# A change to a kernel

A Trainium2 kernel in Tile. Each change is traced through the code before it is run; then its result is given, and at the end why.

## The inputs

From the reference program:

~~~python
D_MODEL = 1024
BATCH = 1
SEQ = 256
DEPTH = 1
GLA_HEADS = 4
GLA_DK = 32
GLA_DV = 64
GLA_GATE_RANK = 16
GLA_TAU = 16.0
GLA_CHUNK = 64
DIFF_HEADS = 4
DIFF_D = 64
DIFF_QBLOCK = 128
RET_HEADS = 4
RET_DK = 64
RET_DV = 64
RET_CHUNK = 128
T5_BUCKETS = 32
T5_MAX_DIST = 128
N_EXPERTS = 32
TOP_K = 4
D_FF = D_MODEL
SWIGLU_LIMIT = 7.0
SWIGLU_ALPHA = 1.702
MOE_BLOCK = 256
PLE_DIM = 256
DEEPNORM_ALPHA = (2 * DEPTH) ** 0.25
DEEPNORM_BETA = (8 * DEPTH) ** -0.25
LN_EPS = 1e-5
HEAD_NORM_EPS = 1e-5
MIX_WIDTH = GLA_HEADS * GLA_DV + DIFF_HEADS * 2 * DIFF_D + RET_HEADS * RET_DV
IN_SPLITS = (GLA_HEADS * GLA_DK, GLA_HEADS * GLA_DK, GLA_HEADS * GLA_DV, GLA_GATE_RANK, GLA_HEADS * GLA_DV,
             DIFF_HEADS * 2 * DIFF_D, DIFF_HEADS * 2 * DIFF_D, DIFF_HEADS * 2 * DIFF_D,
             RET_HEADS * RET_DK, RET_HEADS * RET_DK, RET_HEADS * RET_DV, RET_HEADS * RET_DV)
IN_WIDTH = sum(IN_SPLITS)
kernel_name = "hymba_gla_diff_retnet_moe_deepnorm"
def setup_inputs(seed: int = 0) -> dict:
    key = jax.random.key(seed)
    ks = jax.random.split(key, 24)
    f32 = jnp.float32
    def nrm(k, shape, scale):
        return jax.random.normal(k, shape, f32) * scale
    return {
        "x": nrm(ks[0], (BATCH, SEQ, D_MODEL), 1.0),
        "p": nrm(ks[1], (DEPTH, BATCH, SEQ, PLE_DIM), 1.0),
        "w_in": nrm(ks[2], (DEPTH, D_MODEL, IN_WIDTH), D_MODEL ** -0.5),
        "w_gla_gate": nrm(ks[3], (DEPTH, GLA_GATE_RANK, GLA_HEADS * GLA_DK), GLA_GATE_RANK ** -0.5),
        "b_gla_gate": nrm(ks[4], (DEPTH, GLA_HEADS * GLA_DK), 0.1),
        "gla_norm_g": 1.0 + nrm(ks[5], (DEPTH, GLA_DV), 0.02),
        "diff_lambda": nrm(ks[6], (DEPTH, 4, DIFF_D), 0.1),
        "diff_norm_g": 1.0 + nrm(ks[7], (DEPTH, 2 * DIFF_D), 0.02),
        "w_out": nrm(ks[8], (DEPTH, MIX_WIDTH, D_MODEL), MIX_WIDTH ** -0.5 * DEEPNORM_BETA),
        "rel_bias": nrm(ks[9], (T5_BUCKETS, DIFF_HEADS), 0.5),
        "ln1_g": 1.0 + nrm(ks[10], (DEPTH, D_MODEL), 0.02),
        "ln1_b": nrm(ks[11], (DEPTH, D_MODEL), 0.02),
        "w_router": nrm(ks[12], (DEPTH, D_MODEL, N_EXPERTS), D_MODEL ** -0.5),
        "b_router": nrm(ks[13], (DEPTH, N_EXPERTS), 0.01),
        "w_gate_up": nrm(ks[14], (DEPTH, N_EXPERTS, D_MODEL, 2 * D_FF), D_MODEL ** -0.5),
        "b_gate_up": nrm(ks[15], (DEPTH, N_EXPERTS, 2 * D_FF), 0.01),
        "w_down": nrm(ks[16], (DEPTH, N_EXPERTS, D_FF, D_MODEL), D_FF ** -0.5 * DEEPNORM_BETA),
        "b_down": nrm(ks[17], (DEPTH, N_EXPERTS, D_MODEL), 0.01),
        "w_ple_gate": nrm(ks[18], (DEPTH, D_MODEL, D_MODEL), D_MODEL ** -0.5),
        "b_ple_gate": nrm(ks[19], (DEPTH, D_MODEL), 0.01),
        "w_ple_proj": nrm(ks[20], (DEPTH, PLE_DIM, D_MODEL), PLE_DIM ** -0.5 * DEEPNORM_BETA),
        "ln2_g": 1.0 + nrm(ks[21], (DEPTH, D_MODEL), 0.02),
        "ln2_b": nrm(ks[22], (DEPTH, D_MODEL), 0.02),
    }
def setup_inputs(seed=0):
    import zlib
    import numpy as np
    out = dict(_drawn_inputs(seed))
    spreads = {}
    factors = {'b_gla_gate': 3.85,
     'gla_norm_g': 6.635,
     'diff_norm_g': 3.616,
     'b_router': 3.117,
     'b_gate_up': 8.0,
     'b_down': 8.0,
     'b_ple_gate': 57.266,
     'ln2_g': 7.544,
     'ln2_b': 7.784}
    for name, (base, spread) in spreads.items():
        noise = np.random.default_rng([zlib.crc32(name.encode()), seed]).standard_normal(out[name].shape)
        drawn = base * np.exp(spread * noise) if base else spread * noise
        out[name] = __import__('jax').numpy.asarray(drawn.astype(out[name].dtype))
    for name, factor in factors.items():
        out[name] = (out[name] * factor).astype(out[name].dtype)
    return out
~~~

## The kernel

This version passes the check below. Parts that the changes do not touch are left out, as marked.

~~~python
import math
from contextlib import nullcontext, ExitStack
import numpy as np
import concourse.bass as bass
import concourse.tile as tile
from concourse import mybir
from concourse._compat import with_exitstack
F32 = mybir.dt.float32
F32R = mybir.dt.float32r
BF16 = mybir.dt.bfloat16
I32 = mybir.dt.int32
U32 = mybir.dt.uint32
AF = mybir.ActivationFunctionType
ALU = mybir.AluOpType
AX = mybir.AxisListType
COMPUTE = (mybir.EngineType.PE, mybir.EngineType.Activation, mybir.EngineType.DVE)
PSUM = bass.MemoryType.PSUM
P = 128
D = 1024
S = 256
NT = S // P
NK = D // P
NE = 32
NSLOT = 64
NOVER = 32
ALPHA = 2.0 ** 0.25
LAM_INIT = 0.2
EPS = 1e-5
NEG = -1.0e30
LEVELS = (256, 128, 64, 32, 16, 8, 4, 2)
RING = 11
NWARM = 30
BIG = 3.0e38
BIAS_AT = 3
LN2_AT = 15
WORDER = (0, 3, 1, 2)
PLE_AT = (9, 10, 11, 12)
GENERAL_AT = 19
NRUN = NE
C_DEC = 0
C_COS = C_DEC + 1024
C_SIN = C_COS + 256
C_HSEL = C_SIN + 256
C_BIG = C_HSEL + 6
C_ID = 0
C_IOTA = C_ID + 128
C_TRI = C_IOTA + 64
C_BUCK = C_TRI + 128
C_SMALL = C_BUCK + 256
R_LN1G = 0
R_LN1B = 8
R_PLEB = 16
R_GLAB = 24
R_GLAG = 25
R_DIFG = 26
R_RELB = 28
R_GLR = 32
R_GG = R_GLR + 256
R_WR = R_GG + 128
R_RBROW = R_WR + 256
R_ALL = R_RBROW + 32
O_GQ, O_GV, O_GO, O_DQ, O_DK, O_DV = 0, 256, 528, 784, 1296, 1808
O_RQ, O_RK, O_RV, O_RG = 2320, 2576, 2832, 3088
ZORDER = (O_GO, O_RG, O_GQ, O_RQ, O_RK, O_GV, O_RV, O_DQ, O_DK, O_DQ + 256, O_DK + 256, O_DV, O_DV + 256)
NATURAL = (O_GV, O_RV, O_DV, O_DV + 256)
def shape_constants():
# ... lines 67 to 78 left out
    c[:, C_COS:C_COS + 256] = np.tile(np.cos(ph), (1, 2)).T
    c[:, C_SIN:C_SIN + 256] = np.tile(np.sin(ph) * sgn, (1, 2)).T
# ... lines 81 to 83 left out
        same = (i[:, None] // b) == (t[None, :] // b)
# ... lines 85 to 140 left out
def kernel_body(ctx, tc, x, xT_in, pT_in, w_in, w_out, diff_lambda, params, bgu_in, w_gate_up,
# ... lines 142 to 144 left out
    cp = ctx.enter_context(tc.tile_pool(name="cp", bufs=1))
    ring = ctx.enter_context(tc.tile_pool(name="ring", bufs=1))
    dram = ctx.enter_context(tc.tile_pool(name="dram", bufs=1, space=bass.MemoryType.DRAM))
    ps = ctx.enter_context(tc.tile_pool(name="ps", bufs=1, space=PSUM))
# ... lines 149 to 152 left out
    def open_slot(dtype=F32, pick=0):
        s = free.pop(pick)
        serial[0] += 1
        t = ring.tile([P, 4096], dtype, name=f"u{serial[0]}", tag=f"slot{s}")
        halves_of[s] = [t, dtype, {0, 1}]
        return s
    def take(key, s, which):
        t, _, rest = halves_of[s]
        rest.difference_update(which)
        where[key] = s, which
        return t[:, 2048 * min(which):2048 * (max(which) + 1)]
    def half_of(dtype):
        return next((s for s, (_, d, rest) in halves_of.items() if len(rest) == 1 and d == dtype), None)
    def give(key):
        s, which = where.pop(key)
        rest = halves_of[s][2]
        rest.update(which)
        if len(rest) == 2:
            halves_of.pop(s)
            free.append(s)
    pending = []
    loaded = {}
    def want(key, fn, dtype=F32, size=1):
        pending.append((key, fn, dtype, size))
    def aside(fn):
        pending.append((None, fn, None, 0))
# ... lines 179 to 191 left out
    def done(key):
        loaded.pop(key)
        give(key)
        pump()
    def temps(*keys, dtype=F32):
        s = open_slot(dtype, -1)
        for n, key in enumerate(keys):
            loaded[key] = take(key, s, (n,))
        return [loaded[key] for key in keys]
    def retake(old, key):
        loaded[key] = loaded.pop(old)
        where[key] = where.pop(old)
        return loaded[key]
    def carve(t, *shapes):
        res, o = [], 0
        for sh in shapes:
            n = int(np.prod(sh))
            v = t[:, o:o + n]
            if len(sh) == 2:
                v = v.rearrange("p (a b) -> p a b", a=sh[0])
            o += n
            res.append(v)
        return res
    def load_cols(c, parts):
        def fn(u):
            n, src = 2048 // parts, w_in[ZORDER.index(c)]
            for i in range(parts):
                nc.sync.dma_start(u[:, i * n:(i + 1) * n], src[:, i * n:(i + 1) * n])
            return u
        return fn
    def load_blocks(src, k):
        def fn(u):
            nc.sync.dma_start(u, src)
            return u.rearrange("p (k c) -> p k c", k=k)
        return fn
    def load_halves(src):
        def fn(u):
            for sl in (slice(0, 1024), slice(1024, 2048)):
                nc.sync.dma_start(u[:, sl], src[:, sl])
            return u.rearrange("p (h c w) -> p c h w", h=2, c=8)
        return fn
    def load_flat(src):
        def fn(u):
            nc.sync.dma_start(u, src)
            return u
        return fn
    def load_bd(u):
        nc.sync.dma_start(u[:NE, :D], b_down[0])
        return u[:NE, :D]
    def load_x(u):
        nc.sync.dma_start(u, x)
        return u.rearrange("p (t d) -> p t d", t=NT)
    def load_ln2(u):
        nc.sync.dma_start(u[0:1, :], ln2)
        return u
    mixer = ExitStack()
    mp = mixer.enter_context(tc.tile_pool(name="mp", bufs=1))
    xT = temps("xT")[0].rearrange("p (k t) -> p k t", k=NK)
    def load_first_cols(u):
        xu = xT.rearrange("p k t -> p (k t)")
        for q in range(4):
            sl = slice(512 * q, 512 * q + 512)
            nc.sync.dma_start(xu[:, sl], xT_in[:, sl])
            nc.sync.dma_start(u[:, sl], w_in[ZORDER.index(O_GO)][:, sl])
        return u
# ... lines 257 to 296 left out
    ci = cp.tile([P, C_TRI], F32, name="ci")
    par = cp.tile([P, R_ALL], F32, name="par")
    bgu = cp.tile([P, 2, 8, NE], F32, name="bgu")
    epsc = cp.tile([P, 1], F32, name="epsc")
    onec = cp.tile([P, 1], F32, name="onec")
    ident = ci[:, C_ID:C_ID + 128]
# ... lines 303 to 311 left out
    A = t1u.rearrange("p (h t c) -> p h t c", h=4, t=2)
    A0, A1 = A[:, :, 0], A[:, :, 1, :P]
    yT = mp.tile([P, 2, S], F32, name="yT")
# ... lines 315 to 325 left out
    sr = mp.tile([P, 4, S], F32, name="sr")
    sq2, rs2 = [sr[:, 0], sr[:, 1]], [sr[:, 2], sr[:, 3]]
    turns = {}
    def turn(views):
        n = turns.get(id(views), 0)
        turns[id(views)] = n + 1
        return views[n % 2]
# ... lines 333 to 337 left out
    aT = [mp.tile([P, 3 * P], F32, name=f"aT{h}") for h in range(4)]
    def load_first():
        nc.sync.dma_start(par, params)
        nc.sync.dma_start(tribuck, small[:, C_TRI:])
        nc.sync.dma_start(ci, small[:, :C_TRI])
    def load_second():
        nc.sync.dma_start(lfb, bass.AP(tensor=diff_lambda.tensor, offset=diff_lambda.offset, ap=[[0, P], [1, 256]]))
        nc.sync.dma_start(ct[:, :C_BIG], big)
        nc.sync.dma_start(lmask, lmask_in)
    def load_third():
        nc.sync.dma_start(bgu, bgu_in.rearrange("p (m n e) -> p m n e", m=2, n=8))
    pump()
    def keep_warm(n, warm, n_cols=512):
        pwm = ps.tile([P, 512], F32, name="pwm", tag="s", bufs=4)
        for _ in range(n):
            nc.tensor.matmul(pwm[:, :n_cols], warm, warm[:, None, :].to_broadcast([P, n_cols // P, P]), start=True, stop=True)
# ... lines 354 to 358 left out
        sl = slice(2 * h, 2 * h + 2)
        nc.scalar.copy(xh[:, sl, :], xT[:, sl, :])
        nc.vector.tensor_tensor(xl[:, sl, :], xT[:, sl, :], xh[:, sl, :].bitcast(F32), op=ALU.subtract)
    def ps_z(name):
        return ps.tile([P, 512], F32, name=name, tag="z", bufs=4)
    def ps_s(name):
        return ps.tile([P, 512], F32, name=name, tag="s", bufs=4)
    nsplit = [0]
    def split(half):
        w = whl[nsplit[0] % 4]
        nsplit[0] += 1
        a = half.shape[1]
        wh, wl = (w[:, i].rearrange("p (a b) -> p a b", a=a) for i in range(2))
        nc.scalar.copy(wh, half)
        nc.vector.tensor_tensor(wl, half, wh.bitcast(F32), op=ALU.subtract)
        return wh, wl
    def z_transposed(c):
        u = loaded["z", c].rearrange("p (j k c) -> p j k c", j=2, k=NK)
        pz = ps_z("pzt").rearrange("p (j t) -> p j t", j=2)
        parts = [split(u[:, j]) for j in range(2)]
        done(("z", c))
        for j, (wh, wl) in enumerate(parts):
            for k in range(NK):
                nc.tensor.matmul(pz[:, j, :], wh[:, k, :], xh[:, k, :], start=k == 0, stop=False)
                nc.tensor.matmul(pz[:, j, :], wh[:, k, :], xl[:, k, :], start=False, stop=False)
            for k in range(NK):
                nc.tensor.matmul(pz[:, j, :], wl[:, k, :], xh[:, k, :], start=False, stop=k == NK - 1)
        return pz
# ... lines 387 to 400 left out
    def z_unsplit(c):
        u = loaded["z", c].rearrange("p (k c) -> p k c", k=NK)
        pz = [ps_z("pzu")[:, :S] for _ in range(2)]
        for k in range(NK):
            for j in range(2):
                nc.tensor.matmul(pz[j], u[:, k, j * P:(j + 1) * P], xT[:, k, :], start=k == 0, stop=k == NK - 1)
        done(("z", c))
        return pz
    def silu_gate(g, pz):
        e = turn(s2)
        for j in range(2):
            nc.scalar.activation(e[:, j, :], pz[j], AF.Sigmoid)
            nc.vector.tensor_tensor(g[:, j, :], pz[j], e[:, j, :], op=ALU.mult)
# ... lines 414 to 427 left out
    tri = mp.tile([P, P], BF16, name="tri")
# ... lines 429 to 432 left out
    bdram = dram.tile([4, 512], F32, name="bdram")
# ... lines 434 to 452 left out
    nc.vector.tensor_tensor_scan(cumG, onec.to_broadcast([P, S]), lx, 0.0, op0=ALU.mult, op1=ALU.add)
# ... lines 454 to 460 left out
    dgs = mp.tile([P, NT * 4], F32, name="dgs")
# ... lines 462 to 498 left out
    ls = mp.tile([P, 2], F32, name="ls")
# ... lines 500 to 502 left out
    nlam = mp.tile([P, 1], F32, name="nlam")
    nc.vector.tensor_tensor(nlam, ls[:, 1:2], ls[:, 0:1], op=ALU.subtract)
    nc.vector.tensor_scalar(nlam, nlam, LAM_INIT, None, op0=ALU.subtract)
    difg = mp.tile([P, 1], F32, name="difg")
    nc.vector.tensor_scalar(difg, par[:, R_DIFG:R_DIFG + 1], 1.0 - LAM_INIT, None, op0=ALU.mult)
    mix = {}
    def mixed(key, old, units):
        u = retake(old, key).rearrange("p (i a k t) -> p i a k t", i=2, a=2, k=2)
        for n, i in enumerate(units):
            mix[i] = u[:, n, 0], u[:, n, 1]
    def split_mixed(i):
        v = (gog, dout[:, 0:2], dout[:, 2:4], rgg)[i]
        mh, ml = mix[i]
        ins = nc.scalar.copy(mh, v)
        nc.vector.tensor_tensor(ml, v, mh.bitcast(F32), op=ALU.subtract)
        return ins
    s3.append(t5u[:, 1536:2048].rearrange("p (m t) -> p m t", m=2))
    turns["s3"] = 0
    def turn3():
        n = turns["s3"]
        turns["s3"] = n + 1
        return s3[n % 3]
    dS, dp = {}, {}
    def diff_start(h, qz, kz):
        q, kt = qp[h % 2], a1s[:, h % 2]
        nc.scalar.activation(q, qz, AF.Copy, scale=0.125)
        nc.scalar.copy(kt, kz)
        pS = dS[h] = [ps_s("pS") for _ in range(2)]
        for t in range(NT):
            nk = (t + 1) * P
            for m in range(2):
                r = slice(m * 64, (m + 1) * 64)
                nc.tensor.matmul(pS[m][:, t * P:t * P + nk], q[r, t * P:(t + 1) * P], kt[r, :nk], start=True, stop=True)
    def diff_softmax(h, t):
# ... lines 537 to 540 left out
        mx = mp.tile([P, 2], F32, name="mx", tag="mx", bufs=4)
        nc.vector.tensor_reduce(mx, s[:, :, :nk], axis=AX.X, op=ALU.max, negate=True)
        sm = mp.tile([P, 2], F32, name="sm", tag="sm", bufs=4)
# ... lines 544 to 552 left out
    def diff_turn(h, t):
        s = dp.pop((h, t))
        pat = ps_s("pat")
        n = (t + 1) * P
        for b in range(t + 1):
            nc.tensor.transpose(pat[:, b * P:(b + 1) * P], s[:, 0, b * P:(b + 1) * P], ident)
        nc.scalar.copy(aT[h][:, t * P:t * P + n], pat[:, :n])
# ... lines 560 to 563 left out
    def rotate(pz, o):
        nc.vector.stream_shuffle(sw, pz, swap)
        t1 = turn(on2)
        nc.vector.tensor_tensor(t1, pz, cosT, op=ALU.mult)
        nc.vector.tensor_tensor(sw, sw, sinT, op=ALU.mult)
        nc.vector.tensor_tensor(o, t1, sw, op=ALU.add)
    blk64 = mp.tile([P, P], F32, name="blk64")
# ... lines 571 to 573 left out
    blk128 = mp.tile([P, P], F32, name="blk128")
    nc.gpsimd.memset(blk128, 1.0 / 128.0)
    def head_norm(o, po, blk, gcol):
        sq, rs = turn(sq2), turn(rs2)
        nc.scalar.activation(sq, po, AF.Square)
        pm = ps_s("pm")
        nc.tensor.matmul(pm[:, :S], blk, sq, start=True, stop=True)
        nc.scalar.activation(rs, pm[:, :S], AF.Ln, bias=epsc)
        nc.scalar.activation(rs, rs, AF.Exp, scale=-0.5)
        o = rs if o is None else o
        nc.vector.scalar_tensor_tensor(o, po, gcol, rs, op0=ALU.mult, op1=ALU.mult)
        return o
    def diff_out(*heads):
        pos = {}
        for h in heads:
            a = aT[h].rearrange("p (a b) -> p a b", a=3)
            po = pos[h] = ps_s("po")
            nc.tensor.matmul(po[:, :S], dvs[:, 0, h * P:(h + 1) * P], a[:, 0:2, :], start=True, stop=False)
            nc.tensor.matmul(po[:, P:S], dvs[:, 1, h * P:(h + 1) * P], a[:, 2, :], start=False, stop=True)
        for h in heads:
            head_norm(dout[:, h, :], pos[h][:, :S], blk128, difg)
    def pair_out(v, a0, a1, pr, gcol, gate):
        po = ps_s("po")
        for j in range(2):
            h = 2 * pr + j
            nc.tensor.matmul(po[j * 64:(j + 1) * 64, :S], v[:, 0, h * 64:(h + 1) * 64], a0[:, j, :],
                             start=True, stop=False)
            nc.tensor.matmul(po[j * 64:(j + 1) * 64, P:S], v[:, 1, h * 64:(h + 1) * 64], a1[:, j, :],
                             start=False, stop=True)
        o = head_norm(None, po[:, :S], blk64, gcol)
        nc.vector.tensor_tensor(gate[:, pr, :], gate[:, pr, :], o, op=ALU.mult)
# ... lines 605 to 609 left out
    a1s = mp.tile([P, 2, 2 * P], F32, name="a1s")
# ... lines 611 to 638 left out
    rbr = mp.tile([1, NE], F32, name="rbr")
# ... lines 640 to 643 left out
    wsum = mp.tile([P, NE], F32, name="wsum")
# ... lines 645 to 647 left out
    rsc = mp.tile([P, 2, NE], F32, name="rsc")
# ... lines 649 to 701 left out
        for nb in range(2):
            pw[t, nb] = ps_z("pw")
    def project(t, nb, i, kk_, first, last):
        wh, wl = parts[i][kk_]
        mh, ml = mix[i]
        sl = slice(nb * 512, (nb + 1) * 512)
        tk = slice(t * P, (t + 1) * P)
        nc.tensor.matmul(pw[t, nb], mh[:, kk_, tk], wh[:, 0, sl], start=first, stop=False)
        nc.tensor.matmul(pw[t, nb], ml[:, kk_, tk], wh[:, 0, sl], start=False, stop=False)
        nc.tensor.matmul(pw[t, nb], mh[:, kk_, tk], wl[:, 0, sl], start=False, stop=last)
    def layer_norm_scale(st, pool):
        mv = pool.tile([P, 2], F32, name="mv", tag="mv", bufs=2)
        nc.vector.bn_aggr(mv, st.rearrange("p a b -> p (a b)"))
        nc.scalar.activation(mv[:, 1:2], mv[:, 1:2], AF.Ln, bias=epsc)
        nc.scalar.activation(mv[:, 1:2], mv[:, 1:2], AF.Exp, scale=-0.5)
        return mv
    ones = mp.tile([P, P], BF16, name="ones")
    nc.gpsimd.memset(ones, 1.0)
    G = cp.tile([P, NT, NE], F32, name="G")
    posm = cp.tile([P, NT, NE], F32, name="posm")
    cnt = cp.tile([1, NE + 1], I32, name="cnt")
    lg = cp.tile([P, NT, NE + 4], F32, name="lg")
    m8 = cp.tile([P, NT, 8], F32, name="m8")
    mb = cp.tile([P, NT, NE], BF16, name="mb")
    nc.gpsimd.memset(lg[:, :, NE:], BIG)
    xnh = cp.tile([P, NT, D], F32R, name="xnh")
    xnl = cp.tile([P, NT, D], F32R, name="xnl")
    identr = cp.tile([P, P], F32R, name="identr")
    nc.scalar.copy(identr, ident)
    def residual(t, nb):
        sl = slice(nb * 512, (nb + 1) * 512)
        nc.vector.scalar_tensor_tensor(xs[:, t, sl], xs[:, t, sl], ALPHA, pw[t, nb], op0=ALU.mult, op1=ALU.add)
        nc.vector.bn_stats(st[t][:, nb, :], xs[:, t, sl])
    xnT = {}
    halves = (sr[:, 0:2], sr[:, 2:4], a1s, yT)
    def turn_half(t, nb):
        pt = ps_z("ptx").rearrange("p (k c) -> p k c", k=4)
        v = halves[2 * t + nb].rearrange("p a (b c) -> p (a b) c", b=2)
        for k in range(4):
            tr = nc.tensor.transpose(pt[:, k, :], xs[:, t, (4 * nb + k) * P:(4 * nb + k + 1) * P], ident)
        ev = nc.vector.tensor_copy(v, pt) if t and nb else nc.scalar.copy(v, pt)
        xnT[t, nb] = v
        return tr, ev
    def logits(t, nb):
        tk = slice(t * P, (t + 1) * P)
        for k in range(4):
            nc.tensor.matmul(plt[t][k * NE:(k + 1) * NE, :P], wrt[:, 4 * nb + k, :], xnT[t, nb][:, k, :],
                             start=nb == 0, stop=nb == 1)
        if nb:
            (nc.vector.tensor_copy if t else nc.scalar.copy)(lgT[:, tk], plt[t][:, :P])
    def choose(t):
# ... lines 753 to 760 left out
        rep = mp.tile([P, NE + 4], F32, name="rep", tag="rep", bufs=2)
# ... lines 762 to 764 left out
    def normalise(t, mv):
        nmr = mp.tile([P, 1], F32, name="nmr", tag="nmr", bufs=2)
        nc.vector.scalar_tensor_tensor(nmr, mv[:, 0:1], -1.0, mv[:, 1:2], op0=ALU.mult, op1=ALU.mult)
        for nb in range(2):
            sl = slice(nb * 512, (nb + 1) * 512)
            nc.scalar.activation(xs[:, t, sl], xs[:, t, sl], AF.Identity, scale=mv[:, 1:2], bias=nmr)
# ... lines 771 to 792 left out
    st = [mp.tile([P, 2, 6], F32, name=f"st1{t}") for t in range(NT)]
# ... lines 794 to 797 left out
        for nb in range(2):
# ... lines 799 to 802 left out
        for nb in range(2):
# ... lines 804 to 818 left out
    xn = xs
    nc.tensor.matmul(ppos[:, 0:NE], tri, mb[:, 0, :], start=True, stop=True)
    nc.tensor.matmul(ppos[:, NE:2 * NE], ones, mb[:, 0, :], start=True, stop=False)
    nc.tensor.matmul(ppos[:, NE:2 * NE], tri, mb[:, 1, :], start=False, stop=True)
    nc.vector.scalar_tensor_tensor(posm.rearrange("p t e -> p (t e)"), ppos, 1.0, mb.rearrange("p t e -> p (t e)"),
                                   op0=ALU.add, op1=ALU.mult)
    nc.tensor.matmul(pcn, ones, mb[:, 0, :], start=True, stop=False)
    nc.tensor.matmul(pcn, ones, mb[:, 1, :], start=False, stop=True)
    keep_warm(NWARM, ident[:, 0:64].bitcast(BF16), 256)
    def gates():
        nc.vector.tensor_copy(cnt[:, :NE], pcn[0:1])
        nc.vector.tensor_reduce(cnt[:, NE:], pcn[0:1], axis=AX.X, op=ALU.max)
        nm = cp.tile([P, NT], F32, name="nm")
        ex = cp.tile([P, NT, NE], F32, name="ex")
        sx = cp.tile([P, NT], F32, name="sx")
# ... lines 834 to 836 left out
        nc.vector.tensor_tensor(ex, ex, mb, op=ALU.mult)
        nc.vector.tensor_reduce(sx, ex, axis=AX.X, op=ALU.add)
        nc.vector.reciprocal(sx, sx)
        nc.vector.tensor_tensor(G, ex, sx[:, :, None].to_broadcast([P, NT, NE]), op=ALU.mult)
    if "G" in dbg:
        nc.gpsimd.dma_start(dbg["posm"], posm)
    mixer.close()
    ep = ctx.enter_context(tc.tile_pool(name="ep", bufs=1))
    rm = {}
    placed = [None]
    xe = ep.tile([P, NK, 4 * NSLOT], F32, name="xe")
    def bind(e):
        if e == 2:
            rm["yh"], rm["yl"] = carve(loaded["out"], (D,), (D,))
            return
        if e == 1:
            rm["yacc"] = loaded["acc"].rearrange("p (t d) -> p t d", t=NT)
            nc.gpsimd.memset(loaded["acc"], 0.0)
            return
        rm["gs"], *rm["act"] = carve(loaded["act"], (2, 512), (8, NSLOT), (8, NSLOT))
        rm["g"], rm["sg"], rm["y"] = carve(loaded["swi"], (8, NSLOT), (8, NSLOT), (D,))
        rm["yo"], rm["CTo"], rm["Po"] = carve(loaded["swi"], (256,), (S,), (NT, 4 * NOVER))
    def onehot(o, pos, eng=nc.vector):
        for t in range(NT):
            eng.tensor_scalar(o[:, t], iota[:, :o.shape[-1]], pos[:, t:t + 1], None, op0=ALU.is_equal)
    def affine_evac(o, pg, k, on_vector=0):
        gcol, bcol = par[:, R_LN1G + k:R_LN1G + k + 1], par[:, R_LN1B + k:R_LN1B + k + 1]
        if on_vector:
            nc.vector.tensor_scalar(o, pg, gcol, bcol, op0=ALU.mult, op1=ALU.add)
        else:
            nc.scalar.activation(o, pg, AF.Identity, scale=gcol, bias=bcol)
    def affine_transposed():
        x1T = loaded["x1T"].rearrange("p (k t) -> p k t", k=NK)
        for t in range(NT):
            for q in range(2):
                pt = ps_s("ptx")
                for k in range(4):
                    ch = slice((4 * q + k) * P, (4 * q + k + 1) * P)
                    for n, v in enumerate((xnh, xnl)):
                        nc.tensor.matmul(pt[:, k * P:(k + 1) * P], v[:, t, ch], identr, start=n == 0, stop=n == 1)
                for k in range(4):
                    affine_evac(x1T[:, 4 * q + k, t * P:(t + 1) * P], pt[:, k * P:(k + 1) * P], 4 * q + k, k % 2)
        return x1T
    def group(e):
        return 0 if e < 2 else 1 + (e - 2) // 4
    def first_of(g):
        return 0 if g == 0 else 4 * g - 2
    def size_of(g):
        return min(4, NRUN - first_of(g)) if g else 2
    def onehots(g):
        n = size_of(g)
        Pm = ep.tile([P, NT, n, NSLOT], F32R, name="Pm", tag="Pm", bufs=1)
        sh = [P, NT, n, NSLOT]
        placed[0] = nc.vector.tensor_tensor(Pm, iota[:, None, None, :NSLOT].to_broadcast(sh),
                                            posm[:, :, first_of(g):first_of(g) + n, None].to_broadcast(sh),
                                            op=ALU.is_equal)
        return Pm
    def gather(g, Pm):
        n = size_of(g) * NSLOT
        w = 4 if g == 0 else 2
        for q in range(NK // w):
            pg = ps_s("pgx").rearrange("p (k s) -> p k s", k=w)
            for j in range(w):
                ch = slice((w * q + j) * P, (w * q + j + 1) * P)
                for t in range(NT):
                    hot = Pm[:, t].rearrange("p e s -> p (e s)")
                    if g == 0:
                        nc.tensor.matmul(pg[:, j, :n], xn[:, t, ch], hot.bitcast(F32), start=t == 0, stop=t == NT - 1)
                        continue
                    for i, v in enumerate((xnh, xnl)):
                        nc.tensor.matmul(pg[:, j, :n], v[:, t, ch], hot, start=t + i == 0, stop=t + i == NT)
            for j in range(w):
                affine_evac(xe[:, w * q + j, :n], pg[:, j, :n], w * q + j, j % 2)
    def split_stream():
        for t in range(NT):
            nc.scalar.copy(xnh[:, t], xn[:, t])
            nc.vector.tensor_tensor(xnl[:, t], xn[:, t], xnh[:, t].bitcast(F32), op=ALU.subtract)
        done("xs")
    def gather_gates(g, Pm):
        o = 2 * g - first_of(group(2 * g))
        Cm = ep.tile([P, NT, 2, NSLOT], F32, name="Cm", tag="Cm", bufs=1)
        nc.vector.tensor_tensor(Cm, Pm[:, :, o:o + 2].bitcast(F32),
                                G[:, :, 2 * g:2 * g + 2, None].to_broadcast([P, NT, 2, NSLOT]), op=ALU.mult)
        pct = ps_s("pct")
        for t in range(NT):
            nc.tensor.transpose(pct[:, t * P:(t + 1) * P], Cm[:, t].rearrange("p e s -> p (e s)"), ident)
        if 2 * g + 2 == NRUN:
            CT = ep.tile([P, S], F32, name="CT")
            nc.vector.tensor_copy(CT, pct[:, :S])
            return CT
        PT = ep.tile([P, S], F32R, name="PT", tag="PT", bufs=2)
        gate = ep.tile([P, 1], F32, name="gate", tag="gate", bufs=2)
        nc.vector.tensor_scalar(PT, pct[:, :S], 0.0, None, op0=ALU.is_gt)
        nc.vector.tensor_reduce(gate, pct[:, :S], axis=AX.X, op=ALU.add)
        return PT, gate
    def swiglu(act, g, sg, pg, pu, bgu, e):
        sh = list(act.shape)
        bg, bu = (bgu[:, m, :, e:e + 1].to_broadcast(sh) for m in range(2))
        nc.vector.tensor_tensor(g, pg, bg, op=ALU.add)
        nc.vector.tensor_scalar(g, g, 7.0, None, op0=ALU.min)
        nc.scalar.activation(sg, g, AF.Sigmoid, scale=1.702)
        nc.vector.tensor_tensor(act, pu, bu, op=ALU.add)
        nc.vector.tensor_scalar(act, act, 7.0, -7.0, op0=ALU.min, op1=ALU.max)
        nc.vector.scalar_tensor_tensor(act, act, 1.0, g, op0=ALU.add, op1=ALU.mult)
        nc.vector.tensor_tensor(act, act, sg, op=ALU.mult)
    def weigh(gate, y):
        yh, yl = rm["yh"], rm["yl"]
        for nb in range(2):
            sl = slice(nb * 512, (nb + 1) * 512)
            nc.scalar.activation(yh[:, sl], y[:, sl], AF.Copy, scale=gate)
            nc.vector.scalar_tensor_tensor(yl[:, sl], y[:, sl], gate, yh[:, sl].bitcast(F32),
                                           op0=ALU.mult, op1=ALU.subtract)
        return yh, yl
    def combine_pair(PT, ys):
        yacc = rm["yacc"]
        for t in range(NT):
            for nb in range(2):
                sl = slice(nb * 512, (nb + 1) * 512)
                pcb = ps_s("pcb")
                for i, v in enumerate(ys):
                    nc.tensor.matmul(pcb, PT[:, t * P:(t + 1) * P], v[:, sl], start=i == 0, stop=i == 1)
                nc.vector.tensor_tensor(yacc[:, t, sl], yacc[:, t, sl], pcb, op=ALU.add)
    def expert_up(e, pgu=None, ks=range(NK)):
        c0 = (e - first_of(group(e))) * NSLOT
        pgu = pgu or [ps_z("pgu") for _ in range(2)]
        for k in ks:
            w = loaded["gu", e, k // 2][:, k % 2 * 2048:(k % 2 + 1) * 2048]
            for b in range(2):
                for hf in range(2):
                    nc.tensor.matmul(pgu[b][hf * 64:(hf + 1) * 64, :], xe[:, k, c0:c0 + NSLOT],
                                     w[:, b * 1024 + hf * 512:b * 1024 + (hf + 1) * 512],
                                     start=k == 0, stop=k == NK - 1)
            if k % 2:
                done(("gu", e, k // 2))
        return pgu
    def expert_evac(pgu):
        gs = rm["gs"]
        nc.scalar.copy(gs[:, 0, :], pgu[0])
        nc.vector.tensor_copy(gs[:, 1, :], pgu[1])
    def expert_act(e):
        gs = rm["gs"]
        pT = [ps_s("ptg"), ps_s("ptu")]
        for m in range(2):
            for j in range(2):
                for b in range(2):
                    n = (j * 2 + b) * 128
                    nc.tensor.transpose(pT[m][:, n:n + 128], gs[:, b, j * 256 + m:j * 256 + m + 255:2], ident)
        act = rm["act"][e % 2]
        v = [q.rearrange("p (n s) -> p n s", n=8) for q in pT]
        swiglu(act, rm["g"], rm["sg"], v[0], v[1], bgu, e)
        return act
    def expert_down(e, act, y):
        py = ps_s("py")
        for f in range(8):
            blk, j = f // 2, f % 2
            w = loaded["dn", e, f // 4]
            for nb in range(2):
                nc.tensor.matmul(py[nb * 64:(nb + 1) * 64, :], act[:, j * 4 + blk, :],
                                 w[:, f % 4, nb * 512:(nb + 1) * 512], start=f == 0, stop=f == 7)
            if f % 4 == 3:
                done(("dn", e, f // 4))
        r = (e % 2) * 64
        nc.scalar.copy(y[r:r + 64, 0:512], py[0:64, :])
        nc.vector.tensor_copy(y[r:r + 64, 512:1024], py[64:128, :])
    def over_onehot(pos, tag="Pr"):
        Po = ep.tile([P, NT, NOVER], F32R, name=tag, tag=tag)
        onehot(Po, pos)
        return Po
    def over_gather(Po):
        px = ps_s("pox").rearrange("p (k s) -> p k s", s=64)
        for k in range(NK):
            for t in range(NT):
                for i, v in enumerate((xnh, xnl)):
                    nc.tensor.matmul(px[:, k, :NOVER], v[:, t, k * P:(k + 1) * P], Po[:, t, :],
                                     start=t + i == 0, stop=t + i == NT)
        xo = ep.tile([P, NK, NOVER], F32, name="xo", tag="xo")
        for k in range(NK):
            affine_evac(xo[:, k, :], px[:, k, :NOVER], k)
        return xo
    def over_scatter(pos, gate):
        Po = rm["Po"].rearrange("p t (q s) -> p t q s", q=4)
        for t in range(NT):
            nc.vector.tensor_scalar(Po[:, t], iota[:, None, :NOVER].to_broadcast([P, 4, NOVER]), pos[:, t:t + 1],
                                    gate[:, t:t + 1], op0=ALU.is_equal, op1=ALU.mult)
        pct = ps_s("poc")
        for t in range(NT):
            nc.tensor.transpose(pct[:, t * P:(t + 1) * P], Po[:, t].rearrange("p q s -> p (q s)"), ident)
        CTo = rm["CTo"]
        nc.vector.tensor_copy(CTo, pct[:, :S])
        return CTo
    def over_up(pgu, xo, weight, ks):
        for k in ks:
            for b in range(4):
                nc.tensor.matmul(pgu[b * 32:(b + 1) * 32, :], xo[:, k, :], weight(k, b),
                                 start=k == 0, stop=k == NK - 1, tile_position=(0, b * 32))
    def over_act(act, pgu, bgu, e):
        gs = ep.tile([P, 512], F32, name="gso", tag="gso")
        nc.scalar.copy(gs, pgu)
        pT = ps_s("pto")
        for m in range(2):
            for j in range(2):
                n = (m * 2 + j) * 128
                nc.tensor.transpose(pT[:, n:n + 128], gs[:, j * 256 + m:j * 256 + m + 255:2], ident)
        v = pT.rearrange("p (m n s) -> p m n s", m=2, n=8)
        go, sgo = (ep.tile([P, 8, NOVER], F32, name=n, tag=n) for n in ("go", "sgo"))
        swiglu(act, go, sgo, v[:, 0], v[:, 1], bgu, e)
    def over_down(act, weight, CTo):
        py = ps_s("pyo")
        for f in range(8):
            blk, j = f // 2, f % 2
            for q in range(4):
                nc.tensor.matmul(py[q * 32:(q + 1) * 32, :256], act[:, j * 4 + blk, :], weight(f, q),
                                 start=f == 0, stop=f == 7, tile_position=(0, q * 32))
        yo = rm["yo"]
        nc.scalar.copy(yo, py[:, :256])
        yacc = rm["yacc"]
        pcb = [ps_s("pcbo").rearrange("p (t c) -> p t c", t=NT) for _ in range(4)]
        for t in range(NT):
            for q in range(4):
                r = slice(q * 32, (q + 1) * 32)
                nc.tensor.matmul(pcb[q][:, t], CTo[r, t * P:(t + 1) * P], yo[r], start=True, stop=True,
                                 tile_position=(q * 32, 0))
        for q in range(4):
            sl = slice(q * 256, (q + 1) * 256)
            nc.vector.tensor_tensor(yacc[:, :, sl], yacc[:, :, sl], pcb[q], op=ALU.add)
    def gu_part(e):
        return lambda k, b: loaded["gu", e, k // 2][:, k % 2 * 2048 + b * 512:k % 2 * 2048 + (b + 1) * 512]
    def dn_part(e):
        if e == NRUN - 1:
            return lambda f, q: (loaded["dn", e, q][:, f] if q > 1 else
                                 loaded["dn", e, 0][:, f, q * 256:(q + 1) * 256])
        return lambda f, q: loaded["dn", e, f // 4][:, f % 4, q * 256:(q + 1) * 256]
    def over_pos(e):
        po = ep.tile([P, NT], F32, name="opos", tag="opos", bufs=3)
        nc.vector.tensor_scalar(po, posm[:, :, e], float(NSLOT), None, op0=ALU.subtract)
        return po
    def load_count(c, engines=mybir.ALL_ENGINES):
        ins, vals = nc.values_load_multi_w_load_instructions(
            c, engines=engines, min_val=0, max_val=S,
            skip_runtime_bounds_check_because="a sum of 256 zeros and ones")
        for i in ins:
            tc.keep_in_program_order(i)
        return vals[0]
    def general():
        n_max = load_count(cnt[0:1, NE:NE + 1])
        with tc.If(n_max > NSLOT + NOVER):
            gp = ep.tile([P, 2, NT, NE], F32, name="gp")
# ... lines 1084 to 1086 left out
            gc = ep.tile([1, NE], I32, name="gc")
# ... lines 1088 to 1091 left out
            with tc.For_i(0, NRUN, 1) as ie:
                n = load_count(gc[0:1, 0:1])
                pos = ep.tile([P, NT], F32, name="opos", tag="opos", bufs=3)
                nc.vector.tensor_copy(pos, gp[:, 0, :, 0])
                with tc.If(n > NSLOT + NOVER):
                    with tc.For_i(0, (n - (NSLOT + 1)) // NOVER, 1):
                        def up(k, b):
                            w = wst[b % 2]
                            nc.gpsimd.dma_start(w, w_gate_up[bass.ds(ie, 1), k // 2, :, k % 2 * 2048 + b * 512:
                                                           k % 2 * 2048 + (b + 1) * 512].squeeze(0))
                            return w
                        def down(f, q):
                            w = wst[q % 2][:, :256]
                            nc.gpsimd.dma_start(w, w_down[bass.ds(ie, 1), f // 4, :,
                                                        (f % 4) * 1024 + q * 256:(f % 4) * 1024 + (q + 1) * 256].squeeze(0))
                            return w
                        acto = ep.tile([P, 8, NOVER], F32, name="acto", tag="acto", bufs=2)
# ... lines 1109 to 1111 left out
                        over_down(acto, down, over_scatter(pos, gp[:, 1, :, 0]))
                        nc.vector.tensor_scalar(pos, pos, float(NOVER), None, op0=ALU.subtract)
                for tl in (gp, gb):
                    v = tl.rearrange("p a b e -> p (a b) e")
# ... lines 1116 to 1118 left out
                ti = ep.tile([1, NE], I32, name="gti")
                nc.vector.tensor_copy(ti, gc)
                nc.vector.tensor_copy(gc[:, :NE - 1], ti[:, 1:])
    def load_pT(u):
        pT, w0, w1, sg = carve(u, (2, S), (2, 256), (2, 256), (2, S))
        nc.sync.dma_start(pT.rearrange("p k t -> p (k t)"), pT_in)
        return pT, (w0, w1), sg
    def load_proj(i):
        nc.sync.dma_start(loaded["plt"][1][i % 2].rearrange("p k c -> p (k c)"), w_ple_proj[i])
    def ple(i, x1T):
# ... lines 1129 to 1133 left out
        for j in range(2):
            sl = slice(j * P, (j + 1) * P)
            for k in range(NK):
                nc.tensor.matmul(pg[:, j, :], w[:, k, sl], x1T[:, k, :], start=k == 0, stop=k == NK - 1)
# ... lines 1138 to 1141 left out
        nc.vector.tensor_tensor(sg, sg, pj, op=ALU.mult)
        nc.vector.scalar_tensor_tensor(sg, x1T[:, 2 * i:2 * i + 2, :], ALPHA, sg, op0=ALU.mult, op1=ALU.add)
    def ple_add(i):
        sg = loaded["plt"][2]
        pt = ps_s("plet").rearrange("p (t c) -> p t c", t=NT)
        for t in range(NT):
            for j in range(2):
                nc.tensor.transpose(pt[:, t, j * P:(j + 1) * P], sg[:, j, t * P:(t + 1) * P], ident)
        ysl = rm["yacc"][:, :, i * 256:(i + 1) * 256]
        nc.vector.tensor_tensor(ysl, ysl, pt, op=ALU.add)
    def output_bias():
        bd, yacc = loaded["bd"], rm["yacc"]
        GT = ep.tile([NE, S], F32, name="GT", tag="xo")
        pgt = ps_s("pgt")
        for t in range(NT):
            nc.tensor.transpose(pgt[:NE, t * P:(t + 1) * P], G[:, t, :], ident)
        nc.vector.tensor_copy(GT, pgt[:NE, :S])
        for t in range(NT):
            for nb in range(2):
                sl = slice(nb * 512, (nb + 1) * 512)
                pb = ps_s("pbd")
                nc.tensor.matmul(pb, GT[:, t * P:(t + 1) * P], bd[:, sl], start=True, stop=True)
                nc.vector.tensor_tensor(yacc[:, t, sl], yacc[:, t, sl], pb, op=ALU.add)
        done("bd")
    def broadcast_ln2():
        u = loaded["ln2"]
        ones2 = ep.tile([1, P], F32, name="ones2", tag="xo")
        nc.vector.memset(ones2, 1.0)
        for q in range(4):
            sl = slice(q * 512, (q + 1) * 512)
            pl = ps_s("pl2")
            nc.tensor.matmul(pl, ones2, u[0:1, sl], start=True, stop=True)
            nc.scalar.copy(u[:, sl], pl)
    y = None
    hot = onehots(0)
    gather(0, hot)
    n_of, gates_of = {}, {}
    gs_of, act_of, ov_of = {}, {}, {}
    weighed = None
    def count(e):
        n_of[e] = load_count(cnt[0:1, e:e + 1], COMPUTE)
# ... lines 1183 to 1191 left out
    for e in range(NRUN + 1):
        if e < NRUN:
            acto = ep.tile([P, 8, NOVER], F32, name="acto", tag="acto", bufs=2)
            pgo = ps_z("pgo")
            with tc.If(n_of[e] > NSLOT):
                xo = over_gather(hot_o)
                over_up(pgo, xo, gu_part(e), range(NK // 2))
            ov_of[e] = (ov_of[e], acto)
            gs_of[e] = expert_up(e, None, range(2 if e == 1 else NK // 2))
        if e + 1 < NRUN:
            count(e + 1)
            ov_of[e + 1] = over_pos(e + 1)
            hot_o = over_onehot(ov_of[e + 1])
        if e == 1:
            act_of[0] = expert_act(0)
        if e < NRUN and e % 2 == 0:
            gates_of[e // 2] = gather_gates(e // 2, hot)
        if weighed:
            combine_pair(*weighed)
            weighed = None
        if embedded is not None:
# ... lines 1213 to 1215 left out
            embedded = None
        if e < NRUN:
            with tc.If(n_of[e] > NSLOT):
                over_up(pgo, xo, gu_part(e), range(NK // 2, NK))
                over_act(acto, pgo, bgu, e)
        if e == BIAS_AT:
            output_bias()
        if e < NRUN:
            expert_up(e, gs_of[e], range(2 if e == 1 else NK // 2, NK))
        if e < 3:
            bind(e)
        if e == 0:
            expert_evac(gs_of.pop(e))
            split_stream()
        if e + 1 < NRUN and group(e + 1) != group(e):
            hot = onehots(group(e + 1))
            gather(group(e + 1), hot)
        if e >= 1:
            pos, acto = ov_of.pop(e - 1)
            with tc.If(n_of.pop(e - 1) > NSLOT):
                over_down(acto, dn_part(e - 1), over_scatter(pos, G[:, :, e - 1]))
        if e == NRUN - 1:
            expert_evac(gs_of.pop(e))
            act_of[e] = expert_act(e)
            tc.keep_in_program_order(nc.scalar.preload_act_table_set("natural_log_exp_and_others"))
        if e == GENERAL_AT:
            general()
        if e == LN2_AT + 1:
            broadcast_ln2()
        if e >= 1:
            f = e - 1
            if f % 2 == 0:
                y = rm["y"]
            if f == NRUN - 1:
                break
            expert_down(f, act_of.pop(f), y)
        if 0 < e < NRUN - 1:
            expert_evac(gs_of.pop(e))
            act_of[e] = expert_act(e)
        if e >= 1 and f % 2 == 1:
            PT, gate = gates_of.pop(f // 2)
            weighed = PT, weigh(gate, y)
        if e in PLE_AT:
            i = PLE_AT.index(e)
            if i == 0:
                x1T = affine_transposed()
            ple(i, x1T)
            embedded = i
            if i == 3:
                done("x1T")
    f = NRUN - 1
    act = act_of.pop(f)
    l2t = loaded["ln2"].rearrange("p (a d) -> p a d", a=2)
    yacc = rm["yacc"]
    CTl = gates_of.pop(f // 2)
    blocks = [(0, 512), (512, 256), (768, 128), (896, 128)]
    stt = [ep.tile([P, len(blocks), 6], F32, name=f"st{t}") for t in range(NT)]
    def last_down(c0, n):
        h = n // 2
        py = ps_z("pyl")
        for c in range(8):
            blk, j = c // 2, c % 2
            w = loaded["dn", f, c0 // 256][:, c]
            w = w[:, c0 % 256 // P] if n == P else w
            for hf in range(2):
                nc.tensor.matmul(py[hf * 64:(hf + 1) * 64, :h], act[:, j * 4 + blk, :], w[:, hf * h:(hf + 1) * h],
                                 start=c == 0, stop=c == 7)
        nc.scalar.copy(y[64:128, c0:c0 + h], py[0:64, :h])
        nc.vector.tensor_copy(y[64:128, c0 + h:c0 + n], py[64:128, :h])
    def last_combine(i, c0, n):
        sl = slice(c0, c0 + n)
        pcb = [ps_s("pcbl") for _ in range(NT)]
        for t in range(NT):
            nc.tensor.matmul(pcb[t][:, :n], CTl[:, t * P:(t + 1) * P], y[:, sl], start=True, stop=True)
            nc.vector.tensor_tensor(yacc[:, t, sl], yacc[:, t, sl], pcb[t][:, :n], op=ALU.add)
            nc.vector.bn_stats(stt[t][:, i, :], yacc[:, t, sl])
    last_down(*blocks[0])
    for i, (c0, n) in enumerate(blocks):
        if i + 1 < len(blocks):
            last_down(*blocks[i + 1])
        last_combine(i, c0, n)
    mvs = [layer_norm_scale(stt[t], ep) for t in range(NT)]
    for t in range(NT):
        for nb in range(2):
            sl = slice(nb * 512, (nb + 1) * 512)
            nc.vector.scalar_tensor_tensor(yacc[:, t, sl], yacc[:, t, sl], mvs[t][:, 0:1], l2t[:, 0, sl],
                                           op0=ALU.subtract, op1=ALU.mult)
            nc.vector.scalar_tensor_tensor(yacc[:, t, sl], yacc[:, t, sl], mvs[t][:, 1:2], l2t[:, 1, sl],
                                           op0=ALU.mult, op1=ALU.add)
            nc.sync.dma_start(out[0, t * P:(t + 1) * P, sl], yacc[:, t, sl])
_INS = ['x', 'p', 'w_in', 'w_gla_gate', 'b_gla_gate', 'gla_norm_g', 'diff_lambda', 'diff_norm_g',
        'w_out', 'rel_bias', 'ln1_g', 'ln1_b', 'w_router', 'b_router', 'w_gate_up', 'b_gate_up',
        'w_down', 'b_down', 'w_ple_gate', 'b_ple_gate', 'w_ple_proj', 'ln2_g', 'ln2_b']
def kernel(**inputs):
    import concourse.bacc as bacc
    from concourse.bass_utils import run_bass_kernel_spmd
    nc = bacc.Bacc("TRN2", target_bir_lowering=False, num_devices=1, dynamic_dma_scratch_size=1024)
    arrays, args = {}, []
    for name, a in lay_out(inputs).items():
        a = np.ascontiguousarray(a)
        arrays[f"in_{name}_dram"] = a
        args.append(nc.dram_tensor(f"in_{name}_dram", a.shape, mybir.dt.from_np(a.dtype),
                                   kind="ExternalInput").ap())
    o = nc.dram_tensor("out_0_dram", (1, S, D), F32, kind="ExternalOutput").ap()
    with tile.TileContext(nc) as tc:
        kernel_body(tc, *args, o)
    r = run_bass_kernel_spmd(nc, [arrays], core_ids=[0])
    return r.results[0]["out_0_dram"]
~~~

## The check

Each version is built for the chip and then run in the instruction-level simulator with its race detector on. The run must end, and the outputs must be finite and agree with the reference within bounds. A version can fail by a data race, a semaphore race, a deadlock, NaN or inf, wrong values, a read of memory that it has not written, or a refusal by the build. The simulator fills memory that was never written with NaN and refuses most reads of bytes that still belong to an earlier tile. Tile gives a tile its slot at its first write; tiles of one tag take their slots in the order in which the code first writes them, while other ready work may be reordered; a deadlock over slots is found when the kernel is built.

## Change 1, to the kernel above

~~~diff
--- before.py
+++ after.py
@@ -921,9 +921,15 @@
         for t in range(NT):
             nc.tensor.transpose(pct[:, t * P:(t + 1) * P], Cm[:, t].rearrange("p e s -> p (e s)"), ident)
         if 2 * g + 2 == NRUN:
-            CT = ep.tile([P, S], F32, name="CT")
+            CT, CTd = ep.tile([P, S], F32, name="CT"), ep.tile([P, S], F32, name="CTd", tag="PT", bufs=2)
             nc.vector.tensor_copy(CT, pct[:, :S])
-            return CT
+            Cd = ep.tile([P, NT, 2, NSLOT], F32, name="Cm", tag="Cm", bufs=1)
+            nc.vector.tensor_copy(Cd, Cm[:, :, 1:].to_broadcast([P, NT, 2, NSLOT]))
+            pct = ps_s("pct")
+            for t in range(NT):
+                nc.tensor.transpose(pct[:, t * P:(t + 1) * P], Cd[:, t].rearrange("p e s -> p (e s)"), ident)
+            nc.vector.tensor_copy(CTd, pct[:, :S])
+            return CT, CTd
         PT = ep.tile([P, S], F32R, name="PT", tag="PT", bufs=2)
         gate = ep.tile([P, 1], F32, name="gate", tag="gate", bufs=2)
         nc.vector.tensor_scalar(PT, pct[:, :S], 0.0, None, op0=ALU.is_gt)
@@ -1249,6 +1255,14 @@
             if f == NRUN - 1:
                 break
             expert_down(f, act_of.pop(f), y)
+            if f == NRUN - 2:
+                CTl = gates_of.pop(f // 2)
+                for t in range(NT):
+                    for nb in range(2):
+                        sl = slice(nb * 512, (nb + 1) * 512)
+                        pcb = ps_s("pcb")
+                        nc.tensor.matmul(pcb, CTl[0][0:64, t * P:(t + 1) * P], y[0:64, sl], start=True, stop=True)
+                        nc.vector.tensor_tensor(rm["yacc"][:, t, sl], rm["yacc"][:, t, sl], pcb, op=ALU.add)
         if 0 < e < NRUN - 1:
             expert_evac(gs_of.pop(e))
             act_of[e] = expert_act(e)
@@ -1267,7 +1281,8 @@
     act = act_of.pop(f)
     l2t = loaded["ln2"].rearrange("p (a d) -> p a d", a=2)
     yacc = rm["yacc"]
-    CTl = gates_of.pop(f // 2)
+    CTd = CTl[1]
+    ybs = rm["y"][:, 512:]
     blocks = [(0, 512), (512, 256), (768, 128), (896, 128)]
     stt = [ep.tile([P, len(blocks), 6], F32, name=f"st{t}") for t in range(NT)]
     def last_down(c0, n):
@@ -1280,26 +1295,32 @@
             for hf in range(2):
                 nc.tensor.matmul(py[hf * 64:(hf + 1) * 64, :h], act[:, j * 4 + blk, :], w[:, hf * h:(hf + 1) * h],
                                  start=c == 0, stop=c == 7)
-        nc.scalar.copy(y[64:128, c0:c0 + h], py[0:64, :h])
-        nc.vector.tensor_copy(y[64:128, c0 + h:c0 + n], py[64:128, :h])
-    def last_combine(i, c0, n):
-        sl = slice(c0, c0 + n)
-        pcb = [ps_s("pcbl") for _ in range(NT)]
-        for t in range(NT):
-            nc.tensor.matmul(pcb[t][:, :n], CTl[:, t * P:(t + 1) * P], y[:, sl], start=True, stop=True)
-            nc.vector.tensor_tensor(yacc[:, t, sl], yacc[:, t, sl], pcb[t][:, :n], op=ALU.add)
-            nc.vector.bn_stats(stt[t][:, i, :], yacc[:, t, sl])
-    last_down(*blocks[0])
+        yb = ybs[:, c0 // 2:c0 // 2 + h]
+        nc.scalar.copy(yb, py[:, :h])
+        return yb
+    def last_combine(i, c0, n, yb):
+        h = n // 2
+        pcb = [ps_s("pcbl")[:, :n].rearrange("p (t c) -> p t c", t=NT) for _ in range(2)]
+        for t in range(NT):
+            for hf in range(2):
+                r = slice(hf * 64, (hf + 1) * 64)
+                nc.tensor.matmul(pcb[hf][:, t], CTd[r, t * P:(t + 1) * P], yb[r], start=True, stop=True)
+        for hf in range(2):
+            sl = slice(c0 + hf * h, c0 + (hf + 1) * h)
+            nc.vector.tensor_tensor(yacc[:, :, sl], yacc[:, :, sl], pcb[hf], op=ALU.add)
+        for t in range(NT):
+            nc.vector.bn_stats(stt[t][:, i, :], yacc[:, t, c0:c0 + n])
+    yb = last_down(*blocks[0])
     for i, (c0, n) in enumerate(blocks):
-        if i + 1 < len(blocks):
-            last_down(*blocks[i + 1])
-        last_combine(i, c0, n)
+        nxt = last_down(*blocks[i + 1]) if i + 1 < len(blocks) else None
+        last_combine(i, c0, n, yb)
+        yb = nxt
     mvs = [layer_norm_scale(stt[t], ep) for t in range(NT)]
     for t in range(NT):
+        nc.vector.scalar_tensor_tensor(yacc[:, t], yacc[:, t], mvs[t][:, 0:1], l2t[:, 0],
+                                       op0=ALU.subtract, op1=ALU.mult)
         for nb in range(2):
             sl = slice(nb * 512, (nb + 1) * 512)
-            nc.vector.scalar_tensor_tensor(yacc[:, t, sl], yacc[:, t, sl], mvs[t][:, 0:1], l2t[:, 0, sl],
-                                           op0=ALU.subtract, op1=ALU.mult)
             nc.vector.scalar_tensor_tensor(yacc[:, t, sl], yacc[:, t, sl], mvs[t][:, 1:2], l2t[:, 1, sl],
                                            op0=ALU.mult, op1=ALU.add)
             nc.sync.dma_start(out[0, t * P:(t + 1) * P, sl], yacc[:, t, sl])
~~~

### Trace

**Step 1. The hunks in order.**
- Hunk 1, `gather_gates`, last pair only: adds `CTd` (tag "PT", bufs 2, F32 [P, 256]) and `Cd` (name and tag "Cm", bufs=1, F32 [P, 2, 2, 64]). It adds a copy from `Cm` to `Cd`, a second "s" bank `pct`, two transposes and one evacuation. The return becomes a pair.
- Hunk 2, main loop at f = 30: pops the last gates and adds expert 30's part into `yacc` through four "s" banks, each a K = 64 matmul.
- Hunk 3, tail: `CTd = CTl[1]`, `ybs` is columns 512 to 1023 of `rm["y"]`.
- Hunk 4, `last_down` and `last_combine`: one ScalarE copy of `py[:, :h]` on 128 partitions. The combine uses row halves, two banks `pcbl` per block, and `CTd` in place of `CT`.
- Hunk 5, final norm: the first `scalar_tensor_tensor` runs over 1024 columns at once.

**Step 2. When the new branch runs.** `2 * g + 2 == NRUN` with NRUN = 32 gives g = 15, called at e = 30 (`e < NRUN and e % 2 == 0`). group(30) = 1 + 28 // 4 = 8, and first_of(8) = 30, so o = 0 and size_of(8) = 2. `Pm` is [P, 2, 2, 64], and `Pm[:, :, 0:2]` covers experts 30 and 31. The call for g = 15 is always traced, since it sits in a plain Python loop outside any `tc.If`.

**Step 3. Shapes of the copy.** `Cm[:, :, 1:]` is [P, 2, 1, 64], broadcast to [P, 2, 2, 64], with a step of 0 in dim 2. Source and destination are both in SBUF on VectorE with the partition in dim 0. The intent is that both 64-row halves of `CTd` hold expert 31's gates. As an operand this is legal.

**Step 4. Where does `Cd` live?** The lines are:
`Cm = ep.tile([P, NT, 2, NSLOT], F32, name="Cm", tag="Cm", bufs=1)` and
`Cd = ep.tile([P, NT, 2, NSLOT], F32, name="Cm", tag="Cm", bufs=1)`.
Both belong to pool `ep` under tag "Cm", which has one slot of 1024 bytes per partition.

By hand, slot 0 of "Cm":
- g = 0: `Cm` takes slot 0 at its `tensor_tensor`. Two transposes read it, and it is released after them.
- g = 7, a middle trip: the same; the previous `Cm` has only its two transposes as readers, so the new multiply waits for those and proceeds. The multiply reads `Pm` and `G`, not the old `Cm`.
- g = 15: the multiply takes slot 0 for this `Cm`. The two transposes into the first `pct` read it. Then comes `nc.vector.tensor_copy(Cd, Cm[:, :, 1:]...)`, the first write of `Cd` and also a read of `Cm`.

Question: can the copy get its slot? `Cd` receives a slot at its first write, which is the copy. The only slot is held by `Cm`. A tile's release depends on all its accessors, and the copy is an accessor of `Cm`. So the release of `Cm` waits for the copy, and the copy waits for the release of `Cm`. No other slot of the tag exists and no order of other ready work changes this; the copy depends on itself. This is a slot deadlock, found at the build.

Could `Cd` be only a second handle on the same tile because the name is repeated? Every g repeats name "Cm", and each call is a new tile sharing the slot of its tag, so the repeated name does not make it an alias.

**Step 5. `CTd` under tag "PT".** Two slots. `PT` for g = 13 is written at e = 26 and its last reader is `combine_pair` at e = 28. `PT` for g = 14 is written at e = 28 and read at e = 30 in `combine_pair`, traced after `gather_gates(15)`. `CTd` reuses the slot of g = 13, whose readers all come earlier, while g = 14 keeps the other. F32 against F32R has equal size. No cycle arises here; the trouble is confined to "Cm".

**Step 6. PSUM in `gather_gates`.** The second `pct` is another tile of tag "s" with four buffers. The first is read by `tensor_copy(CT, ...)`, traced earlier, so it can be released. Each transpose is a complete write of its own columns. This place is sound.

**Step 7. Hunk 2.** At e = 31, f = 30: `y = rm["y"]` is set since 30 is even, and `expert_down(30)` writes rows 0 to 63. `gates_of.pop(15)` finds the entry from e = 30. `CTl[0][0:64]` and `y[0:64]` share start partition 0; rows 0 to 63 of `CT` are expert 30's slots. At e = 32 the `break` precedes this code, so the pop happens once. Each `pcb` is 512 fp32, one bank.

**Step 8. Tail indices.** Block (0, 512): h = 256, `ybs[:, 0:256]`. (512, 256): h = 128, columns 256 to 383. (768, 128): h = 64, 384 to 447. (896, 128): 448 to 511. These fill `ybs` without overlap. Hunk 2's matmuls read `y[0:64, 512:]` before the overwrite, and Tile tracks that write-after-read. For n = 512, `pcb[hf]` is [P, 2, 256]; `yacc[:, :, sl]` is [P, 2, 256]; they match. Half 0 uses rows 0 to 63 and half 1 rows 64 to 127, both holding expert 31's gates. The two row tiles write separate PSUM tiles, and two live tiles never share a bank, so the row-tile collision described in the Trainium skill's "PSUM — Partial Sum Buffer" does not occur. `bn_stats` follows both adds and covers all n columns.

**Step 9. Final norm.** `yacc[:, t]` and `l2t[:, 0]` are both [P, 1024] in SBUF, with an fp32 [P, 1] scalar; the arithmetic is unchanged. The lines left out, `ple` and `general` among them, do not bear on tag "Cm" at g = 15.

**Step 10. Weighing.** The indexing, gates and tail arithmetic hold together. The one fault is `Cd` asking for the single "Cm" slot in the very instruction that still reads `Cm`. It is certain on every schedule and arises at the build, before any value exists. The forecast is a deadlock over slots.

Verdict before the run: it deadlocks (chance of passing: 3 in 100).

### Result

The version deadlocked.

~~~text
DeadlockException: Deadlock detected!
Tile Cm_10187 (needed by I-10188, InstTensorCopy from kernel.py::927) is waiting for a slot of tag 'Cm' (without tag= or offset=, a tile's tag is its name) of pool 'ep' (bufs=1); all of that tag's slots are held by Cm_10179.
Tile u204_10234 (needed by I-10235, InstDMACopy from kernel.py::224) is waiting for a slot of tag 'slot5' of pool 'ring' (bufs=1); all of that tag's slots are held by u196_9850.
Tile u205_10244 (needed by I-10245, InstDMACopy from kernel.py::224) is waiting for a slot of tag 'slot6' of pool 'ring' (bufs=1); all of that tag's slots are held by u197_9860.
Tile u206_10312 (needed by I-10313, InstDMACopy from kernel.py::224) is waiting for a slot of tag 'slot1' of pool 'ring' (bufs=1); all of that tag's slots are held by u198_9929.
Tile u207_10322 (needed by I-10323, InstDMACopy from kernel.py::224) is waiting for a slot of tag 'slot3' of pool 'ring' (bufs=1); all of that tag's slots are held by u199_9939.
If the tiles on a line above must be live at the same time, raise bufs= for their tag or give some of them another tag.
  line 1341, in kernel: with tile.TileContext(nc) as tc:
~~~

## Trying a fix

Step 4 found it: the copy I-10188 at line 927 wants "Cm" for Cm_10187 while reading its holder, Cm_10179. The four ring loads likely queue behind it. The repair copies expert 31's half over expert 30's inside `Cm`, after its transposes, so no second slot is needed.

~~~diff
--- before.py
+++ after.py
@@ -924,9 +924,8 @@
             CT, CTd = ep.tile([P, S], F32, name="CT"), ep.tile([P, S], F32, name="CTd", tag="PT", bufs=2)
             nc.vector.tensor_copy(CT, pct[:, :S])
-            Cd = ep.tile([P, NT, 2, NSLOT], F32, name="Cm", tag="Cm", bufs=1)
-            nc.vector.tensor_copy(Cd, Cm[:, :, 1:].to_broadcast([P, NT, 2, NSLOT]))
+            nc.vector.tensor_copy(Cm[:, :, 0:1], Cm[:, :, 1:2])
             pct = ps_s("pct")
             for t in range(NT):
-                nc.tensor.transpose(pct[:, t * P:(t + 1) * P], Cd[:, t].rearrange("p e s -> p (e s)"), ident)
+                nc.tensor.transpose(pct[:, t * P:(t + 1) * P], Cm[:, t].rearrange("p e s -> p (e s)"), ident)
             nc.vector.tensor_copy(CTd, pct[:, :S])
             return CT, CTd
~~~

The in-place copy asks for no slot: it waits only for the first two transposes, and the later two wait for it. Source and destination are disjoint 64-column halves, and `CT` already comes from the old contents. No SBUF is added. The remaining risk is a fault in the tail that the deadlock hid, such as a race around the row halves or `ybs`; the printed indices and tag lifetimes speak against it. Chance of passing: 88 in 100.

The patched version passed the check.

The run confirms that the slot deadlock is gone and that no second fault stood behind it for the check; the patched version was not run on a chip. The patch cures the fault: `Cm` takes expert 31's gates in place, after its last use for `CT`. It gives up only the separate tile `Cd`. `bufs=2` at both "Cm" calls of change 1 would also break this cycle, but at 1024 more bytes per partition, which is more room than the printed tiles leave free; it was not run. No run tested the tail's hunks alone.

## Why change 1 failed

The deciding rule is Tile's: a tile gets its slot at its first write, and the slot is released only after the last accessor of the tile that holds it. In the passing kernel each call of `gather_gates` writes one `Cm`, and only its two transposes read it, so no instruction ever needs the old and the new tile at once.

On a chip. The build stops while the instructions are being ordered, so no program exists and nothing reaches a chip.

The trace in hindsight. The trace's forecast was right, and Step 4 decided it.

Step 5 is false in two trips. "its last reader is `combine_pair` at e = 28": `weighed` is set late in e = 28 (f = 27), and `combine_pair` stands earlier in the loop body, so that reader is at e = 29. "read at e = 30 in `combine_pair`": `weighed` for g = 14 is set at e = 30 (f = 29), so that reader is at e = 31. Its conclusion holds, since e = 29 still precedes e = 30, when `CTd` is written.

The trace named no second fault. The failing run settles nothing in Steps 6 to 9; the patched version keeps the tail's code, and in `gather_gates` the tile `Cd` is gone, the copy writes into `Cm` itself, and the last two transposes read `Cm`.

To carry over. When a change adds a tile under a tag whose `bufs` slots may all be held, check that at least one of the tiles holding them has no accessor that is the new tile's first write or can run only after that write.
